# A change to a kernel

A Trainium2 kernel in raw Bass. Each change is traced through the code before it is run; then its result is given, and at the end why.

## The inputs

From the reference program:

~~~python
D_MODEL = 1024
BATCH = 1
SEQ = 512
DEPTH = 1
POOL_WIDTH = D_MODEL // 2
POOL_WINDOWS = (2, 4, 8, 16)
N_POOL_GROUPS = len(POOL_WINDOWS)
POOL_GROUP = POOL_WIDTH // N_POOL_GROUPS
N_HEADS = 8
HEAD_DIM = 64
ATTN_WIDTH = N_HEADS * HEAD_DIM
MOBA_BLOCK = 256
MOBA_TOPK = 3
Q_CHUNK = 32
D_FF = 4 * D_MODEL
N_BRANCHES = 2
IN_WIDTH = POOL_WIDTH + 3 * ATTN_WIDTH + N_BRANCHES * D_MODEL
EPS = 1e-6
NEG = -1e30
CHUNK = 64
D_CONV = D_MODEL
CONV_WIDTH = 31
SSM_EXPAND = 2
D_INNER = SSM_EXPAND * D_MODEL
N_SSM_HEADS = D_INNER // HEAD_DIM
D_STATE = 128
N_GROUPS = 4
SSM_CONV_WIDTH = 4
D_XBC = D_INNER + 2 * N_GROUPS * D_STATE
D_FF_2 = ((8 * D_MODEL // 3 + 255) // 256) * 256
IN_COLS = 2 * D_CONV + D_INNER + D_XBC + N_SSM_HEADS + 2 * D_MODEL
NORM_EPS = 1e-6
LN_EPS = 1e-5
_drawn_inputs = setup_inputs
def setup_inputs(seed=0):
    out = dict(first_inputs(seed))
    for name, value in second_inputs(seed + 1).items():
        if name != "x":
            out[name + "_2"] = value
    return out
def setup_inputs(seed=0):
    import zlib
    import numpy as np
    out = dict(_drawn_inputs(seed))
    spreads = {}
    factors = {'norm_mix_pre': 2.92,
     'b_gate': 8.0,
     'pool_scale': 3.743,
     'norm_mix_post': 3.606,
     'norm_mlp_pre': 4.129,
     'norm_mlp_post': 12.375,
     'b_ada_mix_2': 8.0,
     'norm_mix_w_2': 3.515,
     'conv_dw_b_2': 42.42,
     'conv_ln_w_2': 24.13,
     'conv_ln_b_2': 200.0,
     'ssm_conv_b_2': 59.146,
     'd_skip_2': 200.0,
     'ssm_norm_w_2': 18.254,
     'b_ada_ffn_2': 24.077,
     'norm_ffn_w_2': 8.0}
    for name, (base, spread) in spreads.items():
        noise = np.random.default_rng([zlib.crc32(name.encode()), seed]).standard_normal(out[name].shape)
        drawn = base * np.exp(spread * noise) if base else spread * noise
        out[name] = __import__('jax').numpy.asarray(drawn.astype(out[name].dtype))
    for name, factor in factors.items():
        out[name] = (out[name] * factor).astype(out[name].dtype)
    return out
~~~

## The kernel

This version passes the check below. Parts that the changes do not touch are left out, as marked.

~~~python
from contextlib import ExitStack
import numpy as np
import concourse.bass as bass
from concourse import mybir
F32 = mybir.dt.float32
F32R = mybir.dt.float32r
ACT = mybir.ActivationFunctionType
ALU = mybir.AluOpType
AX = mybir.AxisListType
P = 128
S = 512
D = 1024
# ... lines 13 to 16 left out
QT = S // P
PANEL = 16 * P
# ... lines 19 to 21 left out
GH = 8
# ... lines 23 to 25 left out
FFN_GROUPS = 2
FC = 11
# ... lines 28 to 33 left out
PAIRS = 4
P_PAIR = 0
# ... lines 36 to 46 left out
P_FFN = P_WOUT2 + 4
P_END = P_FFN + FFN_GROUPS * (FC + 8)
# ... lines 49 to 77 left out
def build(nc, x_in, w_in, cols_in, poolw_in, ada_in, c_in, out):
# ... lines 79 to 84 left out
    with ExitStack() as ctx:
        def sb(name, shape, dt=F32):
            return ctx.enter_context(nc.sbuf_tensor(name, shape, dt))
        def sem(name):
            return ctx.enter_context(nc.semaphore(name))
        gemm_bank = [ctx.enter_context(nc.psum_tensor(f"gemm_bank{b}", [P, S], F32)) for b in range(4)]
        aux = [ctx.enter_context(nc.psum_tensor(f"aux_bank{b}", [P, S], F32)) for b in range(4)]
        raw = [sb(f"w_raw{s}", [P, PANEL]) for s in range(2)]
# ... lines 93 to 100 left out
        scratch = sb("scratch", [P, 16, S])
        b_hi = nc.alloc_sbuf_tensor_at("b_hi", [P, KC, S], F32R, offset=b_at)
        b_lo = nc.alloc_sbuf_tensor_at("b_lo", [P, KC, S], F32R, offset=b_at + KC * CHUNK)
        b_raw = scratch[:, KC:2 * KC, :]
        arena_at = nc.sbuf_base
        arena = sb("arena", [P, 32, S])
        f_hi = nc.alloc_sbuf_tensor_at("f_hi", [P, FC, S], F32R, offset=arena_at)
        f_lo = nc.alloc_sbuf_tensor_at("f_lo", [P, FC, S], F32R, offset=arena_at + FC * CHUNK)
        ada_w = [arena[:, 8 + 3 * s:11 + 3 * s, :].rearrange("p a n -> p (a n)") for s in range(ADA_SLOTS)]
        c_row = arena[:, 30:32, :].rearrange("p a n -> p (a n)")
        conv_u = arena[:, 0:8, :]
        y_ssm = arena[:, 8:24, :]
        g_conv = arena[:, 24:32, :]
        g_ssm = arena[:, 0:8, :]
        ssm_out = arena[:, 16:24, :]
        ffn_t = [arena[:, 22 + s, :] for s in range(2)]
        ffn_raw = [arena[:, 24 + s, :] for s in range(2)]
        x_dt = scratch[:, 2:6, :]
        state = scratch[:, 6:9, :]
        cb = scratch[:, 9, :]
        b_t = scratch[:, 10, :]
        c_t = scratch[:, 11, :]
        b_n = sb("b_n", [P, S])[:, :]
        e_row = [scratch[:, 0, :], scratch[:, 1, :], b_t, b_n]
        ln_sq = scratch[:, 0:8, :]
        u_buf = scratch[:, 12:14, :]
# ... lines 127 to 143 stand in the diff
        x_win = [seg_pair[:, 0, :], seg_pair[:, 1, :], state[:, 2, :]]
        dt_x = scratch[0:SSM_HEADS, 4, :]
        dt_e, dt_s, dt_q = [scratch[:, 2, c * P:(c + 1) * P] for c in range(3)]
        dt_r, dt_p = [aux[3][:, c * P:(c + 1) * P] for c in range(1, 3)]
        da_t = scratch[:, 3, 0:P]
# ... lines 149 to 154 left out
        cum_g, dt_g, win_g, dec_g = [sb(n, [P, QT, GH]) for n in ("cum_g", "dt_g", "win_g", "dec_g")]
        gcol = sb("gcol", [P, GCOLS])
        shift_pair = nc.alloc_sbuf_tensor_at("shift_pair", [P, 2 * KC], F32R, offset=cum_at)
        shift_row = arena[0:2, 28, 0:2 * P]
# ... lines 159 to 171 left out
        group_root = sb("group_root", [P, GROUPS * QT])
        sq = sb("sq", [P, 2, S])
# ... lines 174 to 181 stand in the diff
        r_row = acc31[:, 1, :]
        cross = acc31[:, 1, :]
        cross_sum = row_b[:, 1, :]
        gained_sq = [tmp[:, 0, :], tmp[:, 1, :]]
# ... lines 186 to 190 left out
        step3 = [tmp[:, 0, :], tmp[:, 1, :], acc31[:, 0, :]]
        pool_step = {3: arena[:, 20, :], 5: arena[:, 21, :], 7: arena[:, 22, :]}
        new_sq = [arena[:, 23 + n, :] for n in range(7)] + [aux[3][:, :]]
        first_relu = arena[:, 21, :]
# ... lines 195 to 197 left out
        ident = sb("ident", [P, P])
        ones = sb("ones", [P, P])
# ... lines 200 to 208 left out
        w_loaded = [sem(f"w_loaded{s}") for s in range(2)]
        w_hi_ready = sem("w_hi_ready")
        w_lo_ready = sem("w_lo_ready")
        tile_done = sem("tile_done")
        bank_free = [sem(f"bank_free{b}") for b in range(4)]
# ... lines 214 to 217 left out
        w_part_ready = sem("w_part_ready")
        w_low_part = sem("w_low_part")
# ... lines 220 to 226 stand in the diff
        sq_read = sem("sq_read")
        added = [sem("added_dve"), sem("added_pool")]
# ... lines 229 to 238 left out
        s_read = sem("s_read")
        max_ready = sem("max_ready")
# ... lines 241 to 248 stand in the diff
        einsum_done = sem("einsum_done")
        gate_ready = sem("gate_ready")
# ... lines 251 to 264 left out
        mod_ready = sem("mod_ready")
# ... lines 266 to 272 stand in the diff
        cum_stored = sem("cum_stored")
# ... lines 274 to 332 left out
        ginv_ready = sem("ginv_ready")
# ... lines 334 to 340 stand in the diff
        f_hi_ready = sem("f_hi_ready")
# ... lines 342 to 344 left out
        def col(name, k):
            c = COLS[name] + k
            return cols[:, c:c + 1] if isinstance(c, int) else cols[:, bass.ds(c, 1)]
# ... lines 348 to 355 left out
        def chunk(t, k):
            if isinstance(k, int):
                return t[:, k, :]
            return t[:, bass.ds(k, 1), :].rearrange("p a n -> p (a n)")
# ... lines 360 to 363 left out
        def _(sp):
            sp.dma_start(cols[:, 0:KC], cols_in[:, 0:KC]).then_inc(gain_loaded, 16)
            for c in range(FIRST_PIECES):
                loaded = w_part_loaded[c] if c < FIRST_PIECES - 1 else w_loaded[0]
                sp.dma_start(raw[0][:, first_piece(c)], w_in[0][:, first_piece(c)]).then_inc(loaded, 16)
                for k in (2 * c, 2 * c + 1):
                    sp.dma_start(h[:, k, :], x_in[:, k, :]).then_inc(x_loaded[k], 16)
# ... lines 371 to 381 stand in the diff
            parts = [(0, k, k + 2) for k in (0, 2, 4, 6)] + [(1, 0, 2), (1, 2, 4), (1, 4, 6), (1, 6, 7), (1, 7, 8)]
            for n, first, end in parts:
                sp.wait_ge(out_raw, KC * n + end)
                sp.dma_start(out[:, first:end, HALF[n]], a_raw[:, first:end, HALF[n]]).then_inc(out_done, 16)
# ... lines 386 to 398 stand in the diff
                      allow_small_or_imprecise_dtypes=True).then_inc(consts, 1)
            pool.affine_select(out=causal[:, :], in_=ones[:, :], compare_op=ALU.is_ge, fill=0.0, base=0,
                               pattern=[[1, P]], channel_multiplier=-1).then_inc(consts, 1)
            def low_parts(i, s, pieces=range(LOW_PIECES), rounded=None):
                if 0 in pieces:
                    pool.wait_ge(w_loaded[s], 16 * i + 16)
                    pool.wait_ge(*(rounded or (w_hi_ready, 2 * i + s + 1)))
                for q in pieces:
                    w = slice(q * PANEL // LOW_PIECES, (q + 1) * PANEL // LOW_PIECES)
                    ins = pool.tensor_tensor(wlo[s][:, w], raw[s][:, w], whi[s][:, w].bitcast(F32), ALU.subtract)
                    if q == LOW_PIECES - 1:
                        ins.then_inc(w_lo_ready, 1)
            def panels_of(at, until):
                with pool.Fori(at, until) as i:
                    low_parts(i, 0)
                    low_parts(i, 1)
            pool.wait_ge(w_lo_ready, 2)
# ... lines 416 to 441 left out
            panels_of(P_CONV // 2 + 1, P_END // 2)
            if P_END % 2:
                low_parts(P_END // 2, 0)
        @block.tensor
        def _(pe):
            def high_products(bank, slot, blocks, hi, lo, ready=None, of=slice(None)):
                for n, (blk, k) in list(enumerate(blocks))[of]:
# ... lines 449 to 451 left out
                    pe.matmul(gemm_bank[bank][:, :], whi[slot][:, w], hi[:, k, :], start=(n == 0), stop=False)
                    pe.matmul(gemm_bank[bank][:, :], whi[slot][:, w], lo[:, k, :], start=False, stop=False)
            def low_products(bank, slot, blocks, hi):
                last = len(blocks) - 1
                for n, (blk, k) in enumerate(blocks):
                    mm = pe.matmul(gemm_bank[bank][:, :], wlo[slot][:, blk * P:blk * P + P], hi[:, k, :],
                                   start=False, stop=(n == last))
                mm.then_inc(tile_done, 1)
            def tile_high(i, panel, t, p_it, t_it, blocks, hi, lo, ready=None, first=False, of=slice(None)):
# ... lines 461 to 463 left out
                high_products(t % 4, panel % 2, blocks, hi, lo, ready, of)
            def tile_low(i, panel, t, p_it, blocks, hi, first=False):
                if first:
                    pe.wait_ge(w_lo_ready, panel + p_it * i + 1)
# ... lines 468 to 471 left out
            def tile_pair(tiles, hi, lo, hi_ready, lo_ready, low_weights_first):
                for n in range(len(tiles[0][5])):
                    pe.wait_ge(hi_ready[0], hi_ready[1] + n)
                    for i, panel, t, p_it, t_it, blocks in tiles:
# ... lines 476 to 481 left out
                        if low_weights_first:
                            if n == 0:
                                pe.wait_ge(w_lo_ready, panel + p_it * i + 1)
                            pe.matmul(gemm_bank[t % 4][:, :], wlo[panel % 2][:, w], hi[:, k, :], start=False, stop=False)
                if not low_weights_first:
                    for i, panel, t, p_it, t_it, blocks in tiles:
                        pe.wait_ge(w_lo_ready, panel + p_it * i + 1)
# ... lines 489 to 502 left out
            def spread(n):
                pe.wait_ge(rinv_ready, n + 1)
                for j in range(QT):
# ... lines 506 to 515 stand in the diff
                def block(k, t):
                    return slice((2 * k + t) * P, (2 * k + t + 1) * P)
# ... lines 518 to 532 left out
                def low_weights(n):
                    last = n == FIRST_PIECES - 1
                    if last:
                        pe.wait_ge(w_lo_ready, 1)
# ... lines 537 to 550 left out
            def first_sums():
                pe.wait_ge(added[0], 7)
                for j in range(QT):
                    mm = pe.matmul(aux[0][:, j:j + 1], sq_acc[:, j * P:(j + 1) * P], ones[:, 0:1],
                                   start=(j == 0), stop=(j == QT - 1), skip_group_check=True)
                mm.then_inc(sum_done, 1)
            def pair_of_heads(i, first):
                def g(j):
                    tile(i, j // 2, j, 4, 8, wide(j), a_hi, a_lo, first=j % 2 == 0)
                def third(j, part):
                    if part == 0:
                        tile_high(i, j // 2, j, 4, 8, wide(j), a_hi, a_lo, first=j % 2 == 0, of=slice(0, KC // 2))
                    elif part == 1:
                        high_products(j % 4, (j // 2) % 2, wide(j), a_hi, a_lo, of=slice(KC // 2, KC))
                    else:
                        tile_low(i, j // 2, j, 4, wide(j), a_hi, first=j % 2 == 0)
                def scores(qt):
                    if qt == 0:
                        pe.wait_ge(bank_free[0], 2 * i + 2)
                        pe.wait_ge(bank_free[1], 2 * i + 2)
                    else:
                        pe.wait_ge(s_read, 8 * i + 2 * qt)
                    n = P * (qt + 1)
                    for head in range(2):
# ... lines 575 to 603 stand in the diff
                    tile_high(0, 1, 2, 4, 8, wide(2), a_hi, a_lo, first=True)
                    first_sums()
                    tile_high(0, 1, 3, 4, 8, wide(3), a_hi, a_lo, of=slice(0, KC // 2))
                    spread(0)
                    tile_low(0, 1, 2, 4, wide(2), a_hi, first=True)
                    third(3, 1)
                    scores(0)
                    third(3, 2)
                    scores(1)
                    third(4, 0)
                    scores(2)
# ... lines 615 to 621 stand in the diff
                    g(2)
                    scores(0)
# ... lines 624 to 637 stand in the diff
                pair_of_heads(i, False)
            def branch_tiles(panel, t, k0):
# ... lines 640 to 656 left out
            with pe.Fori(0, 2) as i:
# ... lines 658 to 661 left out
            def keep_busy(bank, count):
                for _ in range(count):
                    pe.transpose(aux[bank][:, P:2 * P], ident[:, :], ident[:, :])
            def sums_of_sum(steps, squares_made=None):
# ... lines 666 to 670 left out
                for n, of in enumerate(parts):
                    for j in range(QT):
                        mm = pe.matmul(aux[0][:, j:j + 1], of[:, j * P:(j + 1) * P], ones[:, 0:1],
# ... lines 674 to 676 left out
            def keep_products(bank, count):
                for _ in range(count):
# ... lines 679 to 688 left out
            def first_four():
# ... lines 690 to 693 left out
                for n, k in enumerate(NEW_ORDER):
                    pe.wait_ge(a_hi_ready, 2 * KC + n + 1)
                    for j in range(4):
# ... lines 697 to 700 left out
                        if j < 2:
                            if n == 0:
                                pe.wait_ge(w_lo_ready, P_MLP + 1)
# ... lines 704 to 774 left out
            def first_three():
                three = [(P_DT, T_DT, 0), (P_GRP, T_GRP, 0), (P_GRP, T_GRP + 1, 1)]
                for k in range(KC):
                    pe.wait_ge(a_hi_ready, 3 * KC + k + 1)
                    for panel, t, j in three:
# ... lines 780 to 784 left out
                        if k == 0:
                            pe.wait_ge(w_lo_ready, panel + 1)
# ... lines 787 to 814 left out
            def ssm_group(i, first):
                def g(j):
                    tile(i, P_GRP + j // 2, T_GRP + j, 8, 16, [(2 * k + j % 2, k) for k in range(KC)], a_hi, a_lo,
                         first=j % 2 == 0)
                def third(n):
                    j, part = 12 + n // 3, n % 3
                    blocks = [(2 * k + j % 2, k) for k in range(KC)]
                    if part == 0:
                        tile_high(i, P_GRP + j // 2, T_GRP + j, 8, 16, blocks, a_hi, a_lo, first=j % 2 == 0,
                                  of=slice(0, KC // 2))
                    elif part == 1:
                        high_products((T_GRP + j) % 4, (P_GRP + j // 2) % 2, blocks, a_hi, a_lo, of=slice(KC // 2, KC))
                    else:
                        tile_low(i, P_GRP + j // 2, T_GRP + j, 8, blocks, a_hi, first=j % 2 == 0)
# ... lines 829 to 907 left out
            def gate_tile(j, thirds=(0, 1, 2)):
                blocks = [(2 * k + j % 2, k) for k in range(KC)]
                if 0 in thirds:
                    tile_high(0, P_GATE + j // 2, T_GATE + j, 0, 0, blocks, a_hi, a_lo, first=j % 2 == 0,
                              of=slice(0, KC // 2))
# ... lines 913 to 926 left out
            pe.matmul(aux[1][:, :], ones[:, :], u_sum, start=True, stop=True).then_inc(mean_spread, 1)
# ... lines 928 to 988 left out
            def first_ffn_pair():
                slot = P_FFN % 2
                for k in range(KC):
                    pe.wait_ge(a_hi_ready, A_USE_FFN + k + 1)
                    for t in (T_FFN, T_FFN + 1):
# ... lines 994 to 998 left out
                        if k == 0:
                            pe.wait_ge(w_lo_ready, P_FFN + 1)
# ... lines 1001 to 1083 left out
            pe.wait_ge(w_lo_ready, p_last + 1)
# ... lines 1085 to 1100 left out
        def _(act):
            def round_weights(i, panel, p_it, tile_t, t_it):
                act.wait_ge(w_loaded[panel % 2], 16 * (panel // 2 + 1) + 16 * (p_it // 2) * i)
                if tile_t:
                    act.wait_ge(tile_done, tile_t + t_it * i)
                act.activation(whi[panel % 2][:, :], raw[panel % 2][:, :], ACT.Copy).then_inc(w_hi_ready, 1)
# ... lines 1107 to 1115 left out
            def load_ada(piece, slot):
                act.dma_start(ada_w[slot], ada_in[bass.ds(piece, 1)].rearrange("a p n -> (a p) n")) \
                    .then_inc(ada_loaded[slot], 16)
# ... lines 1119 to 1123 left out
            for n in range(FIRST_PIECES):
                part = first_piece(n)
                act.wait_ge(w_part_loaded[n] if n < FIRST_PIECES - 1 else w_loaded[0], 16)
                act.activation(whi[0][:, part], raw[0][:, part], ACT.Copy) \
# ... lines 1128 to 1133 left out
            round_weights(0, 1, 0, 0, 0)
# ... lines 1135 to 1137 left out
            with act.Fori(0, PAIRS) as i:
                def exps(qt):
                    n = P * (qt + 1)
                    for head in range(2):
                        u = 2 * qt + head
# ... lines 1143 to 1163 stand in the diff
            act.dma_start(c_row, c_in.to_broadcast([P, D])).then_inc(c_loaded, 16)
            for b in range(4):
                act.wait_ge(bank_free[b], 1 + 2 * PAIRS)
            for m in range(KC):
                for k in (8 + m, m):
                    act.activation(gates[:, k, :], gates[:, k, :], ACT.Sigmoid, bias=col("b_gate", k)) \
                        .then_inc(gate_ready, 1)
                act.wait_ge(tile_done, T_BRANCH + m + 1)
                act.activation(y_attn[:, m, :], gemm_bank[m % 4][:, :], ACT.Copy).then_inc(bank_free[m % 4], 1)
                if m % 4 == 3:
                    round_weights(0, P_BRANCH + 2 + m // 4, 0, T_BRANCH + m + 1, 0)
# ... lines 1175 to 1178 left out
            for m in range(KC):
                act.wait_ge(m_ready, m + 1)
                act.activation(a_hi[:, m, :], a_raw[:, m, :], ACT.Copy).then_inc(a_hi_ready, 1)
                if m % 4 == 3:
                    round_weights(0, P_WOUT + m // 4, 0, T_BRANCH + 8 + m + 1, 0)
# ... lines 1184 to 1187 left out
            for i in range(2):
                for j in range(4):
# ... lines 1190 to 1194 left out
                    if 4 * i + j in (1, 3, 5):
                        round_weights(i, P_WOUT + 2 + j // 2, 2, T_WOUT + j + 1, 4)
            roots(1, sum_done, 2)
            round_weights(0, P_MLP + 1, 0, T_MLP, 0)
            act.wait_ge(r_second, 1)
            act.activation(r_row, aux[0][:, :], ACT.Copy).then_inc(r_copied, 1)
# ... lines 1201 to 1208 left out
            round_weights(0, P_MLP + 2, 0, T_MLP + 2, 0)
# ... lines 1210 to 1215 left out
            def mlp(i, first, last):
                for j in range(8):
# ... lines 1218 to 1227 left out
                    if first and j == 1:
                        round_weights(0, P_MLP + 3, 0, T_MLP + 4, 0)
                    elif j % 2 == 1 and not (first and j == 3):
                        round_weights(i, P_MLP + 2 + j // 2, 8, t + 1, 16)
                for j in range(8):
# ... lines 1233 to 1245 left out
                    if last and j == KC - 1:
                        act.wait_ge(w_loaded[P_GRP % 2], 16 * (P_GRP // 2 + 1))
                        act.wait_ge(tile_done, T_DT)
                        for of, ready in ((slice(0, PANEL // 2), first_half), (slice(PANEL // 2, PANEL), w_hi_ready)):
                            act.activation(whi[P_GRP % 2][:, of], raw[P_GRP % 2][:, of], ACT.Copy).then_inc(ready, 1)
                    elif j % 2 == 1:
                        round_weights(i, P_MLP + 6 + j // 2, 8, t + 1, 16)
            mlp(0, True, False)
            with act.Fori(1, MLP_GROUPS - 1) as i:
# ... lines 1255 to 1271 left out
            act.activation(dt_x, gemm_bank[T_DT % 4][0:SSM_HEADS, :], ACT.Identity,
                           bias=cols[0:SSM_HEADS, COLS["dt_bias"]:COLS["dt_bias"] + 1]).then_inc(bank_free[T_DT % 4], 1)
# ... lines 1274 to 1281 stand in the diff
                act.activation(dec_t[:, :], aux[2][:, P:2 * P], ACT.Exp).then_inc(win_ready2, 1)
                act.activation(win_t[:, :], win_t[:, :], ACT.Exp).then_inc(win_ready2, 1)
                act.wait_ge(cum_step, 1)
                act.dma_start(cum_dram, cum[:, :]).then_inc(cum_stored, 16)
            def ssm_group(i, first, last):
                def grp_round(j):
                    round_weights(i, P_GRP + j // 2 + 2, 8, T_GRP + j + 1, 16)
# ... lines 1289 to 1293 left out
                def load_rows(k):
                    at = GH * i + 2 * k
                    heads = cum_dram[at:at + 2, :] if isinstance(at, int) else cum_dram[bass.ds(at, 2), :]
# ... lines 1297 to 1305 left out
                for q in range(2):
                    src = bank_of(2 * q + 1)
                    act.activation(u_buf[:, q, :], src, ACT.Sigmoid).then_inc(freed(2 * q + 1), 1)
# ... lines 1309 to 1320 left out
                def c4_end(n):
                    j = 4 + n
                    act.wait_ge(freed(j), free_value(T_GRP + j) + 4 * i)
                    if n < 4:
# ... lines 1325 to 1329 left out
                        act.activation(chunk(y_ssm, 4 * i + n), e_row[n % 2], ACT.Copy).then_inc(xcopy, 1)
# ... lines 1331 to 1343 left out
                act.activation(chunk(g_conv, 2 * i), src, ACT.Copy).then_inc(freed(10), 1)
                act.wait_ge(bt_done, i + 1)
                act.activation(b_n, aux[2][:, :], ACT.Copy).then_inc(bn_ready, 1)
                src = bank_of(11)
                act.activation(chunk(g_conv, 2 * i + 1), src, ACT.Copy).then_inc(freed(11), 1)
# ... lines 1349 to 1370 left out
                def z_copy(q):
                    src = bank_of(12 + q)
                    act.activation(zbuf[q], src, ACT.Copy).then_inc(freed(12 + q), 1)
# ... lines 1374 to 1388 left out
                for q in range(2):
                    act.wait_ge(u_sum_step, 2 * i + q + 1)
                    act.activation(chunk(conv_u, 2 * i + q), aux[q][:, :], ACT.Copy).then_inc(uc_ready, 1)
# ... lines 1392 to 1404 left out
            def after(p, t):
                round_weights(0, p + 2, 0, t + 2, 0)
# ... lines 1407 to 1416 left out
            def store_gate(j):
                t = T_GATE + j
                act.wait_ge(tile_done, t + 1)
                act.activation(g_ssm[:, j, :], gemm_bank[t % 4][:, :], ACT.Copy).then_inc(bank_free[t % 4], 1)
# ... lines 1421 to 1449 left out
            for k in range(KC):
                act.activation(g_conv[:, k, :], g_conv[:, k, :], ACT.Sigmoid).then_inc(gc_ready, 1)
# ... lines 1452 to 1458 stand in the diff
                if m < 3:
# ... lines 1460 to 1464 left out
            for m in range(2):
                for j in range(2):
                    t = T_GATE2 + 2 * m + j
                    act.wait_ge(tile_done, t + 1)
                    act.activation(g_ssm[:, 4 + 2 * m + j, :], gemm_bank[t % 4][:, :], ACT.Sigmoid) \
                        .then_inc(bank_free[t % 4], 1)
                after(P_GATE2 + m, T_GATE2 + 2 * m)
                for k in range(4 * m, 4 * m + 4):
                    act.wait_ge(yop_raw, k + 1)
                    act.activation(b_hi[:, k, :], b_raw[:, k, :], ACT.Copy).then_inc(b_hi_ready, 1)
            for k in range(KC):
                act.wait_ge(yop_raw, KC + k + 1)
                act.activation(a_hi[:, k, :], a_raw[:, k, :], ACT.Copy).then_inc(a_hi_ready, 1)
            for m in range(4):
                for j in range(2):
                    t = T_SSM + 2 * m + j
                    act.wait_ge(tile_done, t + 1)
                    act.activation(ssm_out[:, 2 * m + j, :], gemm_bank[t % 4][:, :], ACT.Copy).then_inc(bank_free[t % 4], 1)
                after(P_SSM + m, T_SSM + 2 * m)
            for m in range(4):
                for k in range(2 * m, 2 * m + 2):
                    act.wait_ge(merged, k + 1)
                    act.activation(b_hi[:, k, :], b_raw[:, k, :], ACT.Copy).then_inc(b_hi_ready, 1)
                after(P_SSM + 4 + m, T_SSM + 8 + 2 * m)
            load_table(ACT.Sqrt)
            act.activation(shift_pair[:, :].rearrange("p (k n) -> p k n", n=2)[:, :, 0], mod[:, 24:24 + KC],
                           ACT.Copy).then_inc(shift_ready, 1)
# ... lines 1492 to 1500 left out
            for k in range(KC):
# ... lines 1502 to 1504 left out
                if k == 0:
                    act.wait_ge(shift_done, 1)
                    act.activation(shift_row, aux[2][0:2, 0:2 * P], ACT.Copy).then_inc(shift_read, 1)
            def ffn_up(grp, i, j, p_it, t_it, n_it):
# ... lines 1509 to 1523 left out
                act.activation(chunk(f_hi, kk), ffn_raw[(FC * grp + j) % 2], ACT.Copy).then_inc(f_hi_ready, 1)
# ... lines 1525 to 1551 left out
        def _(dve):
# ... lines 1553 to 1590 left out
            for n in range(FIRST_PIECES):
# ... lines 1592 to 1596 left out
                ins = dve.tensor_tensor(wlo[0][:, part], raw[0][:, part], whi[0][:, part].bitcast(F32), ALU.subtract)
                ins.then_inc(w_lo_ready if last else w_low_part, 1)
# ... lines 1599 to 1608 left out
            for n in range(FIRST_PIECES):
# ... lines 1610 to 1616 stand in the diff
            with dve.Fori(0, PAIRS) as i:
# ... lines 1618 to 1621 left out
                dve.scalar_tensor_tensor(q_s, gemm_bank[0][:, :], HEAD ** -0.5, r_row, ALU.mult, ALU.mult) \
                    .then_inc(bank_free[0], 1)
                store(1, k_s)
                store(2, v_s)
                for qt in range(QT + 1):
                    if qt < QT:
                        n = P * (qt + 1)
                        for head in range(2):
                            u = 2 * qt + head
                            dve.wait_ge(s_done, 8 * i + u + 1)
                            dve.scalar_tensor_tensor(probs[head][:, qt, 0:n], dist[:, S - n:S],
                                                     slopes[:, bass.ds(2 * i + head, 1)],
                                                     aux[head][:, 0:n], ALU.mult, ALU.add).then_inc(s_read, 1)
                        for head in range(2):
                            u = 2 * qt + head
                            dve.wait_ge(s_read, 8 * i + u + 1)
                            dve.tensor_reduce(neg_max[:, u:u + 1], probs[head][:, qt, 0:n], AX.X, ALU.max, negate=True) \
# ... lines 1639 to 1644 stand in the diff
                            u = 2 * qt - 2 + head
                            dve.wait_ge(exp_ready, 8 * i + u + 1)
                            dve.reciprocal(row_inv[:, u:u + 1], row_sum[:, u:u + 1]).then_inc(inv_step, 1)
                        for head in range(2):
                            u = 2 * qt - 2 + head
# ... lines 1650 to 1655 stand in the diff
                store(7, chunk(gates, 4 * i + 3))
                dve.wait_ge(b_hi_ready, i + 1)
# ... lines 1658 to 1660 left out
            dve.wait_ge(bank_free[3], 1 + 2 * PAIRS)
# ... lines 1662 to 1759 left out
            def add_mod(i):
                dve.wait_ge(ada_used, ADA_PIECES * i + ADA_PIECES)
                dve.tensor_tensor(mod[:, bass.ds(12 * i, 12)] if not isinstance(i, int) else mod[:, 12 * i:12 * i + 12],
                                  mod_part[:, :],
                                  cols[:, bass.ds(COLS["b_ada"] + 12 * i, 12)], ALU.add).then_inc(mod_ready, 1)
# ... lines 1765 to 1828 left out
            with dve.Fori(1, MLP_GROUPS - 1) as i:
# ... lines 1830 to 1867 left out
            def softplus_steps():
                n = 0
                def step(ins):
                    nonlocal n
# ... lines 1872 to 1878 stand in the diff
                step(dve.tensor_tensor(dt_q, dt_s, dt_s, ALU.mult))
# ... lines 1880 to 1895 left out
            def ssm_group(i, first, last):
# ... lines 1897 to 1902 left out
                def taps(count, chunks=(0, 1)):
                    for _ in range(count):
# ... lines 1905 to 1914 left out
                dve.tensor_copy(gcol[:, :], cols[:, bass.ds(COLS["group"] + GCOLS * i, GCOLS)]).then_inc(gcol_ready, 1)
                def head_columns():
                    for dst, src in ((cum_g, cum_t), (dt_g, dt_t), (win_g, win_t), (dec_g, dec_t)):
                        dve.tensor_copy(dst[:, :, :],
                                        src[:, :].rearrange("p (c h) -> p c h", c=QT)[:, :, bass.ds(GH * i, GH)]) \
# ... lines 1920 to 1962 left out
                def x_window(c):
# ... lines 1964 to 1967 left out
                    dve.tensor_tensor(dst.rearrange("p (h f) -> p h f", h=GH), a, b, ALU.mult).then_inc(xw_ready, 1)
# ... lines 1969 to 2095 left out
            for k in range(KC + 1):
                if k < KC:
# ... lines 2098 to 2104 left out
                    dve.tensor_tensor(ssm_out[:, k, :], ssm_out[:, k, :], g_ssm[:, k, :], ALU.mult).then_inc(ssm_step, 1)
# ... lines 2106 to 2235 left out
def weight_stream(v):
    def pick(w, chunks):
        return np.concatenate([w[:, c * P:(c + 1) * P] for c in chunks], axis=1)
    w_in, up, down = v["w_in"], v["w_up"], v["w_down"]
# ... lines 2240 to 2260 left out
    for g in range(FFN_GROUPS):
        chunks = range(FC * g, FC * g + FC)
        stream.append(panels(pick(ffn, [c + half for c in chunks for half in (0, FFN_GROUPS * FC)]), KC, 2))
        rows = np.zeros((16 * P, D), np.float32)
# ... lines 2265 to 2309 left out
~~~

## The check

Each version is built for the chip and then run in the instruction-level simulator with its race detector on. The run must end, and the outputs must be finite and agree with the reference within bounds. A version can fail by a data race, a semaphore race, a deadlock, NaN or inf, wrong values, a read of memory that it has not written, or a refusal by the build. The simulator fills memory that was never written with NaN and refuses most reads of bytes that still belong to an earlier tile.

## Change 1, to the kernel above

~~~diff
--- before.py
+++ after.py
@@ -127,17 +127,19 @@
         gates = arena[:, 0:16, :]
         y = arena[:, 0:8, :]
         pool_x = arena[:, 16:20, :]
-        probs = [arena[:, 20:24, :], scratch[:, 4:8, :]]
-        probs_t = [arena[:, 24:28, :], scratch[:, 12:16, :]]
+        probs = [arena[:, 21:25, :], scratch[:, 4:8, :]]
+        turned_p = [arena[:, 20:24, :], scratch[:, 3:7, :]]
+        probs_t = [arena[:, 25:29, :].rearrange("k t n -> k (t n)"), scratch[:, 12:16, :].rearrange("k t n -> k (t n)")]
+        probs_by = [of.rearrange("k (p t j e) -> k j t p e", p=QT, t=QT, j=QT) for of in probs_t]
         y_attn = arena[:, 20:28, :]
-        q_s = arena[:, 28, :]
-        k_s = arena[:, 29, :]
-        v_s = arena[:, 30, :]
-        v_n = arena[:, 31, :]
+        q_s = arena[:, 29, :]
+        k_s = arena[:, 30, :]
+        v_s = arena[:, 31, :]
         win = [arena[:, 28, :], arena[:, 29, :]]
         tmp = sb("tmp", [P, 2, S])
         acc31 = sb("acc31", [P, 2, S])
         sq_acc = acc31[:, 0, :]
+        turned_v, v_raw = tmp[:, 0, :], tmp[:, 1, :]
         first_sq = arena[:, 0:8, :]
         seg_pair = scratch[:, 14:16, :]
         ln_sum = b_n
@@ -174,8 +176,12 @@
         dist_at = nc.sbuf_base
         row_b = sb("row_b", [P, 2, S])
         dist = nc.alloc_sbuf_tensor_at("dist", [P, S], F32, offset=dist_at)
+        v_n = row_b[:, 1, :]
         row_pair = [acc31, row_b, seg_pair]
         seg = [row_pair[hh // 2 % 3][:, hh % 2, :] for hh in range(GH)]
+        v_dram = nc.dram_tensor("v_turned_rows", [P, QT, P], F32, kind="Internal").ap()
+        probs_dram = [nc.dram_tensor(f"probs_turned_rows{head}", [P, QT, QT, P], F32, kind="Internal").ap()
+                      for head in range(2)]
         cum_dram = nc.dram_tensor("cum_rows", [SSM_HEADS, S], F32, kind="Internal").ap()
         sq_sum = dist[:, :]
         y_sq = [sq[:, 0, :], sq[:, 1, :], tmp[:, 0, :], tmp[:, 1, :]]
@@ -220,7 +226,6 @@
         first_squares = sem("first_squares")
         poolw_loaded = sem("poolw_loaded")
         consts = sem("consts")
-        const_step = sem("const_step")
         dve_consts = sem("dve_consts")
         sq_ready = sem("sq_ready")
         sum_done = sem("sum_done")
@@ -241,8 +246,11 @@
         exp_ready = sem("exp_ready")
         inv_step = sem("inv_step")
         probs_ready = sem("probs_ready")
-        t_done = sem("t_done")
-        t_read = sem("t_read")
+        turned = sem("turned")
+        turned_stored = sem("turned_stored")
+        probs_moved = sem("probs_moved")
+        v_moved = sem("v_moved")
+        v_ready = sem("v_ready")
         pv_done = sem("pv_done")
         win_step = sem("win_step")
         win_ready = sem("win_ready")
@@ -266,7 +274,6 @@
         gain2_ready = sem("gain2_ready")
         decay_ready = sem("decay_ready")
         da_ready = sem("da_ready")
-        abs_ready = sem("abs_ready")
         exp_dt_ready = sem("exp_dt_ready")
         dt_step = sem("dt_step")
         cum_step = sem("cum_step")
@@ -334,7 +341,6 @@
         gspread_done = sem("gspread_done")
         yop_raw = sem("yop_raw")
         gc_ready = sem("gc_ready")
-        gs_ready = sem("gs_ready")
         ssm_step = sem("ssm_step")
         merged = sem("merged")
         f_raw = sem("f_raw")
@@ -371,11 +377,47 @@
             sp.dma_start(raw[1][:, :], w_in[1]).then_inc(w_loaded[1], 16)
             sp.dma_start(cols[:, KC:NCOL], cols_in[:, KC:NCOL]).then_inc(params_loaded, 16)
             sp.dma_start(poolw[:, :, :], poolw_in).then_inc(poolw_loaded, 16)
-            with sp.Fori(1, P_END // 2) as i:
-                for s in range(2):
-                    sp.wait_ge(w_lo_ready, 2 * i + s - 1)
-                    sp.dma_start(raw[s][:, :], w_in[bass.ds(2 * i + s, 1)].rearrange("a p n -> (a p) n")) \
-                        .then_inc(w_loaded[s], 16)
+            def load(m, slot):
+                sp.wait_ge(w_lo_ready, m - 1)
+                sp.dma_start(raw[slot][:, :], w_in[bass.ds(m, 1)].rearrange("a p n -> (a p) n")) \
+                    .then_inc(w_loaded[slot], 16)
+            def store_turned(i, qt, count):
+                sp.wait_ge(turned, 9 * i + count)
+                for head in range(2):
+                    sp.dma_start(probs_dram[head][:, :, qt, :], turned_p[head][:, qt, :].rearrange("k (g x) -> k g x", g=QT)) \
+                        .then_inc(turned_stored, 16)
+            def move_turned(first, end):
+                for head in range(2):
+                    to = probs_t[head].rearrange("k (p t x) -> k p t x", p=QT, t=QT)[:, :, first:end, :] \
+                        .rearrange("k p t x -> k p (t x)")
+                    rows = probs_dram[head].rearrange("(p k) g t x -> k p g t x", p=QT)[:, :, :, first:end, :] \
+                        .rearrange("k p g t x -> k p g (t x)")
+                    for g in range(QT):
+                        sp.dma_start(to[32 * g:32 * g + 32], rows[:, :, g, :]).then_inc(probs_moved, 16)
+            load(2, 0)
+            with sp.Fori(0, PAIRS) as i:
+                load(4 * i + 3, 1)
+                load(4 * i + 4, 0)
+                store_turned(i, 0, 2)
+                store_turned(i, 1, 4)
+                sp.wait_ge(turned, 9 * i + 5)
+                sp.dma_start(v_dram, turned_v.rearrange("k (g x) -> k g x", g=QT)).then_inc(turned_stored, 16)
+                store_turned(i, 2, 7)
+                sp.wait_ge(turned_stored, 16 * 9 * i + 16 * 7)
+                rows = v_dram.rearrange("(p k) g x -> k p g x", p=QT)
+                for g in range(QT):
+                    sp.dma_start(v_raw[32 * g:32 * g + 32, :].rearrange("k (p x) -> k p x", p=QT), rows[:, :, g, :]) \
+                        .then_inc(v_moved, 16)
+                move_turned(0, 3)
+                load(4 * i + 5, 1)
+                store_turned(i, 3, 9)
+                sp.wait_ge(turned_stored, 16 * 9 * i + 16 * 9)
+                move_turned(3, 4)
+                load(4 * i + 6, 0)
+            load(4 * PAIRS + 3, 1)
+            with sp.Fori(2 * PAIRS + 2, P_END // 2) as i:
+                load(2 * i, 0)
+                load(2 * i + 1, 1)
             if P_END % 2:
                 sp.wait_ge(w_lo_ready, P_END - 2)
                 sp.dma_start(raw[0][:, :], w_in[P_END - 1]).then_inc(w_loaded[0], 16)
@@ -386,13 +428,13 @@
             sp.wait_ge(out_done, 16 * len(parts))
         @block.gpsimd
         def _(pool):
-            pool.memset(ones[:, :], 1.0).then_inc(const_step, 1)
-            pool.wait_ge(const_step, 1)
+            pool.memset(ones[:, :], 1.0).then_inc(consts, 1)
+            pool.wait_ge(consts, 1)
             pool.affine_select(out=ident[:, :], in_=ones[:, :], compare_op=ALU.is_equal, fill=0.0, base=0,
                                pattern=[[-1, P]], channel_multiplier=1).then_inc(consts, 1)
             pool.iota(dist[:, :], [[-1, S]], base=S - P, channel_multiplier=1,
-                      allow_small_or_imprecise_dtypes=True).then_inc(const_step, 1)
-            pool.wait_ge(const_step, 2)
+                      allow_small_or_imprecise_dtypes=True).then_inc(consts, 1)
+            pool.wait_ge(consts, 3)
             pool.affine_select(out=dist[:, :], in_=dist[:, :], compare_op=ALU.is_ge, fill=MASKED, base=S - P,
                                pattern=[[-1, S]], channel_multiplier=1).then_inc(consts, 1)
             pool.iota(recip_count[:, :], [[1, 16]], base=1, channel_multiplier=0,
@@ -506,10 +548,10 @@
                     mm = pe.matmul(aux[1][:, j * P:(j + 1) * P], rinv[:, j:j + 1].to_broadcast([P, P]), ident[:, :],
                                    start=True, stop=True)
                 mm.then_inc(r_ready, 1)
-            pe.wait_ge(consts, 1)
+            pe.wait_ge(consts, 2)
             for _ in range(24):
                 pe.transpose(aux[3][:, 0:P], ident[:, :], ident[:, :])
-            pe.wait_ge(consts, 3)
+            pe.wait_ge(consts, 5)
             def first_pair():
                 def chunks(n):
                     return (2 * n, 2 * n + 1)
@@ -575,29 +617,15 @@
                         hp = slice(HEAD * head, HEAD * head + HEAD)
                         pe.matmul(aux[head][:, 0:n], q_s[hp, qt * P:(qt + 1) * P], k_s[hp, 0:n],
                                   start=True, stop=True).then_inc(s_done, 1)
-                def turn_v():
-                    pe.wait_ge(bank_free[2], 2 * i + 2)
-                    for t in range(QT):
-                        mm = pe.transpose(aux[2][:, t * P:(t + 1) * P], v_s[:, t * P:(t + 1) * P], ident[:, :])
-                    mm.then_inc(t_done, 1)
-                def turn_probs(n):
-                    head, j = n % 2, n // 2
-                    if n < 2:
-                        pe.wait_ge(probs_ready, 8 * i + 7 + head)
-                    if n >= 1:
-                        pe.wait_ge(t_read, 9 * i + n)
-                    bank = aux[0 if n % 2 == 0 else 2]
-                    for qt in range(j, QT):
-                        mm = pe.transpose(bank[:, qt * P:(qt + 1) * P], probs[head][:, qt, j * P:(j + 1) * P], ident[:, :])
-                    mm.then_inc(t_done, 1)
                 def values():
-                    pe.wait_ge(t_read, 9 * i + 9)
+                    pe.wait_ge(v_ready, i + 1)
+                    pe.wait_ge(probs_moved, 16 * 16 * i + 16 * 16)
                     pe.wait_ge(b_lo_ready, i + 1)
                     for j in range(QT):
                         for head in range(2):
                             hp = slice(HEAD * head, HEAD * head + HEAD)
                             mm = pe.matmul(aux[3][hp, j * P:S], v_n[:, j * P + HEAD * head:j * P + HEAD * head + HEAD],
-                                           probs_t[head][:, j, j * P:S], start=(j == 0), stop=(j == QT - 1))
+                                           probs_by[head][:, j, j:QT, :, :], start=(j == 0), stop=(j == QT - 1))
                     mm.then_inc(pv_done, 2)
                 if first:
                     first_pair()
@@ -615,7 +643,6 @@
                     third(4, 1)
                     scores(3)
                     third(4, 2)
-                    turn_v()
                 else:
                     tile_pair([(i, 0, j, 4, 8, wide(j)) for j in range(2)], a_hi, a_lo,
                               (a_hi_ready, 1), (a_lo_ready, 1), False)
@@ -624,14 +651,8 @@
                     for part in range(3):
                         third(3, part)
                         scores(part + 1)
-                    turn_v()
                     g(4)
-                turned_behind = ((), (), (0, 1), (2,), (3,), (4,), (5,), (6, 7), ()) if first else \
-                    ((0,), (1,), (2,), (3,), (4,), (5,), (6,), (7,), ())
-                for n in range(9):
-                    third(5 + n // 3, n % 3)
-                    for m in turned_behind[n]:
-                        turn_probs(m)
+                g(5), g(6), g(7)
                 values()
             pair_of_heads(0, True)
             with pe.Fori(1, PAIRS) as i:
@@ -1143,21 +1164,14 @@
                         act.wait_ge(max_ready, 8 * i + u + 1)
                         act.activation(probs[head][:, qt, 0:n], probs[head][:, qt, 0:n], ACT.Exp, bias=neg_max[:, u:u + 1],
                                        accum_out=row_sum[:, u:u + 1]).then_inc(exp_ready, 1)
-                def turned(n):
-                    head, j = n % 2, n // 2
-                    act.wait_ge(t_done, 9 * i + 2 + n)
-                    bank = aux[0 if n % 2 == 0 else 2]
-                    act.activation(probs_t[head][:, j, j * P:S], bank[:, j * P:S], ACT.Copy).then_inc(t_read, 1)
                 round_weights(i, P_PAIR + 2, 4, 2, 8)
                 exps(0), exps(1), exps(2)
                 round_weights(i, P_PAIR + 3, 4, 4, 8)
                 exps(3)
-                act.wait_ge(t_done, 9 * i + 1)
-                act.activation(v_n, aux[2][:, :], ACT.Copy).then_inc(t_read, 1)
-                for n in range(GH):
-                    turned(n)
-                    if n == 3:
-                        round_weights(i, P_PAIR + 4, 4, 6, 8)
+                act.wait_ge(v_moved, 16 * QT * i + 16 * QT)
+                act.activation(v_n.rearrange("k (c p e) -> k c p e", c=QT, p=QT),
+                               v_raw.rearrange("k (p c e) -> k c p e", p=QT, c=QT), ACT.Copy).then_inc(v_ready, 1)
+                round_weights(i, P_PAIR + 4, 4, 6, 8)
                 round_weights(i, P_PAIR + 5, 4, 8, 8)
                 act.wait_ge(pv_done, 2 * i + 2)
                 act.activation(chunk(b_hi, i), aux[3][:, :], ACT.Copy).then_inc(b_hi_ready, 1)
@@ -1274,8 +1288,8 @@
             round_weights(0, P_DT + 2, 0, T_DT + 1, 0)
             def exp_steps():
                 act.wait_ge(dtt_done, 1)
-                act.activation(dt_e, aux[2][:, 0:P], ACT.Abs).then_inc(abs_ready, 1)
-                act.wait_ge(abs_ready, 1)
+                act.activation(dt_e, aux[2][:, 0:P], ACT.Abs).then_inc(exp_dt_ready, 1)
+                act.wait_ge(exp_dt_ready, 1)
                 act.activation(dt_e, dt_e, ACT.Exp, scale=-1.0).then_inc(exp_dt_ready, 1)
             def window_exps():
                 act.wait_ge(last_ready, 1)
@@ -1452,7 +1466,7 @@
             for j in range(4):
                 t = T_GATE + j
                 act.wait_ge(bank_free[t % 4], free_value(t))
-                act.activation(g_ssm[:, j, :], g_ssm[:, j, :], ACT.Sigmoid).then_inc(gs_ready, 1)
+                act.activation(g_ssm[:, j, :], g_ssm[:, j, :], ACT.Sigmoid)
             for m in range(4):
                 if m:
                     after(P_CONV + m, T_CONV + 2 * m)
@@ -1610,7 +1624,7 @@
                 part = first_piece(n)
                 ins = dve.tensor_tensor(wlo[1][:, part], raw[1][:, part], whi[1][:, part].bitcast(F32), ALU.subtract)
             ins.then_inc(w_lo_ready, 1)
-            dve.wait_ge(consts, 3)
+            dve.wait_ge(consts, 5)
             dve.reciprocal(recip_count[:, :], recip_count[:, :]).then_inc(dve_consts, 1)
             dve.wait_ge(dve_consts, HEADS + 3)
             root_row(0)
@@ -1639,6 +1653,9 @@
                                 .then_inc(max_ready, 1)
                     if qt == 3:
                         store(3, chunk(pool_x, i))
+                        dve.wait_ge(bank_free[2], 2 * i + 2)
+                        dve.transpose(turned_v.rearrange("q (g c e) -> q c g e", g=QT, c=QT),
+                                      v_s.rearrange("q (c g e) -> q c g e", c=QT, g=QT)).then_inc(turned, 1)
                     if qt >= 1:
                         n = P * qt
                         for head in range(2):
@@ -1650,6 +1667,12 @@
                             dve.wait_ge(inv_step, 8 * i + u + 1)
                             dve.tensor_scalar(probs[head][:, qt - 1, 0:n], probs[head][:, qt - 1, 0:n], row_inv[:, u:u + 1],
                                               None, ALU.mult).then_inc(probs_ready, 1)
+                        for head in range(2):
+                            u = 2 * qt - 2 + head
+                            dve.wait_ge(probs_ready, 8 * i + u + 1)
+                            dve.transpose(turned_p[head][:, qt - 1, :].rearrange("k (g j e) -> k j g e", g=QT, j=QT)[:, 0:qt, :, :],
+                                          probs[head][:, qt - 1, 0:n].rearrange("q (j g e) -> q j g e", j=qt, g=QT)) \
+                                .then_inc(turned, 1)
                 store(4, chunk(gates, 4 * i))
                 store(5, chunk(gates, 4 * i + 1))
                 store(6, chunk(gates, 4 * i + 2))
@@ -1872,7 +1895,7 @@
                     ins.then_inc(dt_step, 1)
                     n += 1
                     dve.wait_ge(dt_step, n)
-                dve.wait_ge(exp_dt_ready, 1)
+                dve.wait_ge(exp_dt_ready, 2)
                 step(dve.tensor_scalar(dt_s, dt_e, 2.0, None, ALU.add))
                 step(dve.reciprocal(dt_r, dt_s))
                 step(dve.tensor_tensor(dt_s, dt_r, dt_e, ALU.mult))
~~~

### Trace

1. Hunks in order.
- Aliases: `probs[0]` moves to arena 21:25; new `turned_p` at arena 20:24 and scratch 3:7; `probs_t[0]` at arena 25:29, flat; new view `probs_by`; `q_s`, `k_s`, `v_s` at 29, 30, 31; `turned_v`, `v_raw` on `tmp`.
- `v_n` moves to `row_b[:, 1, :]`; new DRAM tensors `v_dram`, `probs_dram`.
- Semaphores: `const_step`, `t_done`, `t_read`, `abs_ready`, `gs_ready` go; `turned`, `turned_stored`, `probs_moved`, `v_moved`, `v_ready` come.
- SP: the weight loop is split and gains stores to DRAM and loads back.
- Pool: `consts` takes all increments; PE waits become 2 and 5.
- PE: `turn_v`, `turn_probs` removed; `values` waits on `v_ready`, `probs_moved` and reads `probs_by`.
- ACT: `turned` removed; `v_n` copied from `v_raw`; Abs counts on `exp_dt_ready`; one `then_inc` dropped.
- DVE: wait `consts` 5; lines added (`bank_free[2]` wait, v transpose, `probs_ready` waits, probs transposes); `exp_dt_ready` wait 2.

2. `consts`. Order on Pool: memset 1, `ident` 2, iota 3, `dist` select 4, `recip_count` iota 5, `causal` 6. Old order: `ident` 1, `dist` 2, `recip_count` 3, `causal` 4. Printed waits 1 to 2 and 3 to 5 map correctly. The iota now incrementing `consts` follows `ident` with no wait, but both come from one engine queue, and the Trainium skill, "PSUM — Partial Sum Buffer", gives the ScalarE, VectorE and GpSimdE queues as strict FIFO. A wait for `causal` at the old value 4 would now pass early; the printed lines do not show whether one exists.

3. `exp_dt_ready`: Abs gives 1, ACT waits 1, Exp gives 2, DVE waits 2. One producer; closed. `gs_ready`: the dropped increment leaves the later read of `g_ssm[:, 0:4]` to `bank_free` increments of later ACT instructions; the DVE waits at that read are left out.

4. Weight loads. Old: panel m waits `w_lo_ready >= m-1`. New: 2, then 4i+3..4i+6 for i=0..3 (3..18), then 19, then `Fori(10, ...)` from 20. Slots equal m%2. No panel is lost or doubled.

5. `turned` count per pair. DVE order: qt=1 gives 1, 2; qt=2 gives 3, 4; qt=3 gives v at 5, then 6, 7; qt=4 gives 8, 9. SP waits 2, 4, 5, 7, 9. All match, with stride 9.

6. `turned_stored`. Stores before the first wait: 2+2+1+2 = 7 DMAs, wait `16*7`, nothing later issued. Then two more, wait `16*9`. `v_moved`: 4 DMAs, wait 64 per pair. `probs_moved`: 8+8 DMAs, wait 256 per pair. Each wait is the full total issued; next-pair DMAs depend on next-pair scores, which follow `values`. No partial count is waited on.

7. Deadlock? Pair 0: SP loads 3, 4, stores, moves, then load 5 (wait `w_lo_ready` 4, panel 3 low part; needs tiles 2, 3 done). PE `g(5)..g(7)` uses panels 2, 3 only. ACT: rounding of panel 3, `exps(3)`, wait `v_moved`; v moves need `turned` 7, which on ACT needs `exps(2)`, not `exps(3)`. Load 6 waits panel 4's low part, rounded by ACT after `tile_done` 6. Rounding of panel 5 needs load 5, issued before `store_turned(i, 3, 9)`. No cycle is found.

8. Who writes `turned_p`? The transpose for tile t writes `[:, 0:t+1, :, :]` of the view `k (g j e) -> k j g e`: in each 128-column group g only columns j*32..j*32+31 for j ≤ t. The store reads the whole row: `turned_p[head][:, qt, :]`, all 512 columns. For t=0 it reads 384 columns the transpose did not write. What is there?
- Head 0, t=0: arena slot 20. Earlier names on it: `probs[0]` slot 0 before the change, now nothing in the pair loop; `y_attn`, `pool_step[3]`, `y_ssm` come later. `first_sq` covers 0:8. So in pair 0, slot 20 has no printed writer except the transpose.
- Head 0, t=1: slot 21 is `probs[0][:, 0]`, written 0:128 only. Columns 128+64..255, and likewise in groups 2 and 3, are unwritten. t=2: slot 22 is written 0:256; columns 352..383 and 480..511 are not.
- Head 1, t=0: scratch slot 3; its earlier writers, if any, are not printed.
So the first `store_turned(0, 0, 2)` copies never-written SBUF into DRAM, certain on every schedule. The simulator fills such bytes with NaN.

9. Do those bytes reach the result? DRAM element [p*32+k, g, t, (j e)] moves to `probs_t` partition 32g+k, column (p, t, j, e). `values` reads `probs_by[:, j, j:QT]`, that is t ≥ j, exactly the written blocks. The unwritten blocks are carried through two DMAs but never multiplied. The output stays finite; the fault is the read by the DMA itself.

10. Layout. The Trainium skill, "VectorE: DVE Perf Modes", says the DVE transposes 32×32 blocks only. Source partition 32p+e', column j*128+32g+k becomes partition 32p+k, column (g, j, e'). After the DMA, partition 32g+k is the key within chunk j, and the free order (t, p, e) is query t*128+32p+e'. Free size (4-j)*128 equals `aux[3][hp, j*P:S]`. For v: channel 32p+e', token c*128+32g+k lands at partition 32g+k, column (p, c, e'); ACT reorders to (c, p, e). Correct. The moving operand has three free dims (t, p, e) with unit inner step; the DVE and ACT operands have three as well. DMA SBUF sides keep partitions in dim 0, with runs of 512 bytes or more.

11. Overlap hazards. `turned_p[0][:, t]` is slot 20+t, which is `probs[0][:, t-1]`. The transpose of tile t writes what the transpose of t-1 read. DVE waits `probs_ready` for tile t, incremented by a later DVE instruction than that transpose, so the read is complete in queue order. Each transpose's input and output slots differ. Next pair: the score write into slot 21 follows `s_done`, PE's `values`, `probs_moved`, and so the stores. Within a pair, `probs[0][:, t]` (slot 21+t) is never a slot under store at its write: slot 21 is stored as t=1, after its use.

12. `turned_v`, `v_raw`, `v_n`. The `bank_free[2]` wait orders the same-engine read of `v_s`. Next pair's v transpose follows `s_done`, hence `values` and `v_ready`. `tmp` and `row_b[:, 1]` have other names (`y_sq`, `gained_sq`, `cross_sum`) whose use near this phase is left out. `probs_t[0]` covers slot 28 and `q_s` is slot 29, both `win`; they shared `q_s`, `k_s` before, and the writers of `win` are left out, so a race between the DMA into slot 28 and a `win` access stays possible.

13. Removed waits. `turn_probs` carried `probs_ready` and `t_read`. Reuse of `aux[0]`, `aux[1]` by next scores is still behind `probs_moved`, which follows all `s_read`. `aux[3]` keeps the `b_lo_ready` wait.

14. Weighing. Counts, layout and ordering close on the printed lines. The certain defect is step 8: the first store reads SBUF columns never written, in pair 0, before any possible race on `win` or `tmp`. The values are discarded (step 9), so a pass is possible if the DMA of such bytes is tolerated, and a report as NaN on the way is possible too. The forecast is a failure at that store as a read of unwritten memory.

Verdict before the run: it reads memory that it has not written, or goes out of bounds (chance of passing: 27 in 100).

### Result

The version read memory that it had not written, or went out of bounds.

~~~text
RuntimeError: Attempt to read data for sbuf tensor arena (id: 19) accessed memory that's partially uninitialized
~~~

## Trying a fix

Step 8 found it: the message's `arena` is the tile behind `turned_p[0]`, and the store of row 0 in `store_turned` takes 512 columns where 128 were written. Both DMA legs must carry only key blocks j ≤ t; trimming the store alone would leave unwritten DRAM for `move_turned`.

~~~diff
--- before.py
+++ after.py
@@ -385,14 +385,17 @@
                 sp.wait_ge(turned, 9 * i + count)
                 for head in range(2):
-                    sp.dma_start(probs_dram[head][:, :, qt, :], turned_p[head][:, qt, :].rearrange("k (g x) -> k g x", g=QT)) \
+                    n = 32 * (qt + 1)
+                    sp.dma_start(probs_dram[head][:, :, qt, 0:n],
+                                 turned_p[head][:, qt, :].rearrange("k (g x) -> k g x", g=QT)[:, :, 0:n]) \
                         .then_inc(turned_stored, 16)
             def move_turned(first, end):
                 for head in range(2):
-                    to = probs_t[head].rearrange("k (p t x) -> k p t x", p=QT, t=QT)[:, :, first:end, :] \
-                        .rearrange("k p t x -> k p (t x)")
-                    rows = probs_dram[head].rearrange("(p k) g t x -> k p g t x", p=QT)[:, :, :, first:end, :] \
-                        .rearrange("k p g t x -> k p g (t x)")
-                    for g in range(QT):
-                        sp.dma_start(to[32 * g:32 * g + 32], rows[:, :, g, :]).then_inc(probs_moved, 16)
+                    to = probs_t[head].rearrange("k (p t x) -> k p t x", p=QT, t=QT)
+                    rows = probs_dram[head].rearrange("(p k) g t x -> k p g t x", p=QT)
+                    for t in range(first, end):
+                        n = 32 * (t + 1)
+                        for g in range(QT):
+                            sp.dma_start(to[32 * g:32 * g + 32, :, t, 0:n], rows[:, :, g, t, 0:n]) \
+                                .then_inc(probs_moved, 16)
             load(2, 0)
             with sp.Fori(0, PAIRS) as i:
@@ -620,5 +623,5 @@
                 def values():
                     pe.wait_ge(v_ready, i + 1)
-                    pe.wait_ge(probs_moved, 16 * 16 * i + 16 * 16)
+                    pe.wait_ge(probs_moved, 16 * 32 * i + 16 * 32)
                     pe.wait_ge(b_lo_ready, i + 1)
                     for j in range(QT):
~~~

Row t now travels as 32·(t+1) columns per group, exactly what its transpose wrote, and `values` reads only those blocks. The moves become 24 + 8 = 32 DMAs per pair, so the wait becomes 512 per pair and reaches 2048 in the last. The seven and nine stores keep their counts. A fault hidden behind the first remains possible: a left-out wait on the renumbered `consts`, or another use of `tmp`, `row_b`, arena slot 28 or scratch slot 3. Chance of passing: 70 in 100.

The patched version passed the check.

The pass confirms that the narrowed rows satisfy the check; the patched version was not run on a chip. The patch cures the fault, since neither DMA leg now takes a column without a writer. "Both DMA legs must carry only" is too strong: full rows would do once every column had a writer. It gives up moving several tiles in one DMA: 16 moves per pair become 32. The forecast's risks on `consts`, `tmp` and `row_b` were guesses at left-out lines.

## Why change 1 failed

The deciding rule comes from the message: the simulator refuses a DMA's read of SBUF that is partly unwritten, whatever becomes of the bytes afterwards. Before the change, the removed ACT copy into `probs_t[head][:, j, j * P:S]` took only the causal blocks that PE had just transposed. By the code the surplus columns never enter a product, so only the checker objects (chip not run).

The trace in hindsight. Step 8 decided it, by the real cause; its counts hold on recount (384 columns in slot 20, then 192 in slot 21 and 64 in slot 22). The message settles step 14's doubt: the read is refused, neither tolerated nor reported as NaN. Step 9's "stays finite" is not run for the failing version. Steps 2, 3 and 12 rested on left-out lines (a `causal` wait, the `g_ssm` waits, the `win` and `tmp` users), as did step 8 for scratch slot 3. Steps 2 and 11 leaned on queue order. Apart from the narrowed stores and moves and the `probs_moved` wait, the patched version keeps the lines those steps discuss, and the simulator reported no race there; the chip is not run.

To carry over. When a change stages a triangular, partly written tile through a DMA, compare the columns that the producer's sliced view writes with the columns that the DMA reads on the first trip, and either narrow the read or find a writer for the remainder, even if it is discarded later.
